# A change to a kernel

A Trainium2 kernel in Tile. Each change is traced through the code before it is run; then its result is given, and at the end why.

## The inputs

From the reference program:

~~~python
D_MODEL = 1024
BATCH = 1
SEQ = 256
DEPTH = 2
HEAD_DIM = 64
H_MLA = 8
H_MOBA = 8
MLA_WIDTH = H_MLA * HEAD_DIM
MOBA_WIDTH = H_MOBA * HEAD_DIM
D_MIX = MLA_WIDTH + MOBA_WIDTH
Q_LORA = 256
KV_LORA = 128
NOPE_DIM = 64
ROPE_DIM = 32
V_DIM = HEAD_DIM
QK_DIM = NOPE_DIM + ROPE_DIM
ROPE_THETA = 10000.0
MOBA_BLOCK = 256
MOBA_TOPK = 3
Q_BLOCK = 128
MOBA_Q_CHUNK = 64
N_BUCKETS = 32
REL_MAX_DIST = 4096
EPS = 1e-6
IN_SPLITS = (Q_LORA, KV_LORA, ROPE_DIM, MLA_WIDTH, MOBA_WIDTH, MOBA_WIDTH, MOBA_WIDTH, MOBA_WIDTH)
IN_OFFSETS = (Q_LORA,
              Q_LORA + KV_LORA,
              Q_LORA + KV_LORA + ROPE_DIM,
              Q_LORA + KV_LORA + ROPE_DIM + MLA_WIDTH,
              Q_LORA + KV_LORA + ROPE_DIM + MLA_WIDTH + MOBA_WIDTH,
              Q_LORA + KV_LORA + ROPE_DIM + MLA_WIDTH + 2 * MOBA_WIDTH,
              Q_LORA + KV_LORA + ROPE_DIM + MLA_WIDTH + 3 * MOBA_WIDTH)
kernel_name = "hybrid_mla_moba_adaln_block"
def setup_inputs(seed: int = 0) -> dict:
    key = jax.random.key(seed)
    ks = jax.random.split(key, 20)
    f32 = jnp.float32
    nrm = lambda k, shape, s: jax.random.normal(k, shape, f32) * s
    return {
        "x": nrm(ks[0], (BATCH, SEQ, D_MODEL), 1.0),
        "c": nrm(ks[1], (BATCH, D_MODEL), 1.0),
        "positions": jnp.broadcast_to(jnp.arange(SEQ, dtype=jnp.int32), (BATCH, SEQ)),
        "norm_g": 1.0 + nrm(ks[2], (DEPTH, D_MODEL), 0.05),
        "w_ada": nrm(ks[3], (DEPTH, D_MODEL, 3 * D_MODEL), 0.5 * D_MODEL ** -0.5),
        "b_ada": nrm(ks[4], (DEPTH, 3 * D_MODEL), 0.01),
        "w_in": nrm(ks[5], (DEPTH, D_MODEL, D_IN), D_MODEL ** -0.5),
        "mla_q_norm_g": 1.0 + nrm(ks[6], (DEPTH, Q_LORA), 0.05),
        "mla_w_uq": nrm(ks[7], (DEPTH, Q_LORA, H_MLA * QK_DIM), Q_LORA ** -0.5),
        "mla_kv_norm_g": 1.0 + nrm(ks[8], (DEPTH, KV_LORA), 0.05),
        "mla_w_ukv": nrm(ks[9], (DEPTH, KV_LORA, H_MLA * (NOPE_DIM + V_DIM)), KV_LORA ** -0.5),
        "mla_q_g": 1.0 + nrm(ks[10], (DEPTH, QK_DIM), 0.05),
        "mla_k_g": 1.0 + nrm(ks[11], (DEPTH, QK_DIM), 0.05),
        "moba_q_g": 1.0 + nrm(ks[12], (DEPTH, HEAD_DIM), 0.05),
        "moba_k_g": 1.0 + nrm(ks[13], (DEPTH, HEAD_DIM), 0.05),
        "w_out": nrm(ks[14], (DEPTH, D_MIX, D_MODEL), D_MIX ** -0.5),
        "rel_bias": nrm(ks[15], (N_BUCKETS, H_MOBA), 0.5),
    }
def setup_inputs(seed=0):
    import zlib
    import numpy as np
    out = dict(_drawn_inputs(seed))
    spreads = {}
    factors = {'norm_g': 7.515,
     'b_ada': 8.0,
     'mla_q_norm_g': 8.0,
     'mla_kv_norm_g': 8.0,
     'mla_q_g': 8.0,
     'mla_k_g': 8.0,
     'moba_q_g': 8.0,
     'moba_k_g': 8.0,
     'rel_bias': 3.187}
    for name, (base, spread) in spreads.items():
        noise = np.random.default_rng([zlib.crc32(name.encode()), seed]).standard_normal(out[name].shape)
        drawn = base * np.exp(spread * noise) if base else spread * noise
        out[name] = __import__('jax').numpy.asarray(drawn.astype(out[name].dtype))
    for name, factor in factors.items():
        out[name] = (out[name] * factor).astype(out[name].dtype)
    return out
~~~

## The kernel

This version passes the check below. Parts that the changes do not touch are left out, as marked.

~~~python
import heapq
from types import SimpleNamespace
import numpy as np
import concourse.bass as bass
import concourse.tile as tile
from concourse import mybir
from concourse._compat import with_exitstack
from concourse.masks import make_identity
F32 = mybir.dt.float32
F32R = mybir.dt.float32r
I32 = mybir.dt.int32
AF = mybir.ActivationFunctionType
ALU = mybir.AluOpType
AX = mybir.AxisListType
PSUM = bass.MemoryType.PSUM
S = 256
NT = 2
D = 1024
KT = 8
DEPTH = 2
H = 8
HD = 64
QKD = 96
EPS = 1e-6
NEG = -1e38
MAGIC = 12582912.0
PI = 3.1415925
RAW = 3
ACC = 2
ADA = 4
SPLITS = 8
LAG = 9
SPARE = 0
FIRST_T = 2
BN = 'P'
UH = 2
HOLD = 1
AHEAD = 4
SLACK = 0.35
URGENT = 2
ADA_T = set()
BIAS = 0.75
WARM = 7
D_LAT = 1.2
D_0 = 5.9
HALVES = 12
DUMMY = 12
PERIOD = (1.4,2)
C_A, W_A = 0, 416
C_GA, C_QB, C_KB, C_VB, C_GB = 416, 928, 1440, 1952, 2464
V_NG, V_B, N_A = 0, 16, 48
V_QN, V_KN, V_MQ, V_MK, V_BQ, V_BK, N_B = 0, 4, 6, 8, 10, 12, 14
EXP_SET = "natural_log_exp_and_others"
SILU_SET = "silu_and_others"
class Clock:
    LAT = 0.22
    def __init__(self):
        self.t = {"T": 0.0, "V": 0.0, "A": 0.0, "D": 0.0}
        self.free = {}
        self.done = {}
        self.heap, self.parked, self.n = [], [], 0
        self.now, self.end, self.engine = 0.0, 0.0, None
    def charge(self, e, us):
        if self.engine not in (None, e):
            self.now = self.end + self.LAT
        self.engine = e
        self.end = self.t[e] = max(self.t[e], self.now) + us
        if us < 0.12 and e == "V":
            self.now = self.end + 0.12
    def mark(self, *keys, at=None):
        for k in keys:
            self.done[k] = self.end + self.LAT if at is None else at
    def have(self, tag, n=1):
        self.free[tag] = [0.0] * n
    def give(self, tag, n=1):
        self.free[tag].extend([self.end + self.LAT] * n)
    def take(self, tag, n=1, spare=0):
        f = self.free[tag]
        while len(f) < n + spare:
            yield lambda: len(f) >= n + spare
        f.sort()
        t = f[n - 1]
        del f[:n]
        yield t
    def until(self, *keys):
        if not all(k in self.done for k in keys):
            yield lambda: all(k in self.done for k in keys)
        yield max(self.done[k] for k in keys)
    def idle(self, e, until=None, slack=None, hold=None):
        slack = SLACK if slack is None else slack
        while self.t[e] > self.now + slack and not (until and until()) or hold and hold():
            yield max(self.t[e] - slack, self.now + 0.1)
    def start(self, gen, at=None):
        self.push(self.end if at is None else at, gen)
    def push(self, at, gen):
        heapq.heappush(self.heap, (at, self.n, gen))
        self.n += 1
    def step(self):
        assert self.heap, ([p[2].__qualname__ + " %d" % p[2].gi_frame.f_lineno for p in self.parked],
                           {k: len(v) for k, v in self.free.items()}, self.t)
        at, _, gen = heapq.heappop(self.heap)
        self.now, self.end, self.engine = at, at, None
        y = next(gen, "end")
        after = self.end + (self.LAT if self.engine else 0.0)
        if y is None:
            self.push(after, gen)
# ... lines 107 to 111 left out
    def wake(self, at):
        ready, self.parked = [p for p in self.parked if p[1]()], [p for p in self.parked if not p[1]()]
        for after, _, gen in ready:
            self.push(max(after, at), gen)
    def pump(self, limit):
        while self.heap and self.heap[0][0] <= limit:
            self.step()
    def run(self, units):
        for needs, unit in units:
            while True:
                self.pump(self.t["T"])
                t = needs()
                if t is None:
                    self.step()
                    continue
                if self.heap and self.heap[0][0] <= t:
                    self.step()
                    continue
                break
            self.now, self.end, self.engine = t, t, None
            unit()
            self.wake(t)
    def finish(self):
        while self.heap:
            self.step()
        assert not self.parked, [p[2].__qualname__ + " %d" % p[2].gi_frame.f_lineno for p in self.parked]
class Metered:
    def __init__(self, engine, name, clock):
        self._engine, self._name, self._clock = engine, name, clock
    def __getattr__(self, op):
        f = getattr(self._engine, op)
        def call(*args, **kw):
            r = f(*args, **kw)
            self._clock.charge(self._name, self._cost(op, kw["out"] if "out" in kw else args[0], args, kw))
            return r
        return call
    def _cost(self, op, out, args, kw):
        us = self._cost1(op, out, args, kw)
        return us * (2 if self._name == "T" and self._clock.t["T"] < WARM else 1)
    def _cost1(self, op, out, args, kw):
        if op == "preload_act_table_set":
            return 1.3
        n = 1
        for d in out.shape[1:]:
            n *= d
        if self._name == "T":
            if "lhsT" not in kw:
                return n / 1200.0
            if kw["lhsT"].dtype != F32:
                return n / 2400.0
            return {32: 0.04 + n / 2400.0, 64: 0.01 + n / 1200.0}.get(out.shape[0], max(0.107, n / 600.0))
        aps = sum(not isinstance(v, (int, float, str)) for k, v in kw.items() if k in ("scale", "bias", "accum_out"))
        if self._name == "A":
            return 0.07 + n / 1200.0 + 0.1 * aps
        if op == "tensor_reduce":
            n *= kw["axis"] is not None and args[1].shape[-1]
        fast = op == "tensor_scalar" and n >= 128 and args[1].space != PSUM
        scalar = op in ("tensor_scalar", "scalar_tensor_tensor") and not isinstance(args[2], float)
        return 0.07 + 0.06 * scalar + n / (1920.0 if fast else 960.0)
@with_exitstack
def trunk(ctx, tc, x, c, positions, norm_g, w_ada, b_ada, w_in, mla_q_norm_g, mla_w_uq,
# ... lines 173 to 175 left out
    pool = lambda name, bufs, **kw: ctx.enter_context(tc.tile_pool(name=name, bufs=bufs, **kw))
    ctx.enter_context(tc.manual_schedule())
    cp = pool("cp", 1)
    wp = pool("wp", 1)
    sp = pool("sp", 1)
    pp = pool("pp", 1, space=PSUM)
    dp = pool("dp", 1, space=bass.MemoryType.DRAM)
    clk = Clock()
    V, A, T, G = Metered(nc.vector, "V", clk), Metered(nc.scalar, "A", clk), Metered(nc.tensor, "T", clk), nc.gpsimd
    done, take, give, until, start, run = clk.done, clk.take, clk.give, clk.until, clk.start, clk.run
    def bank(name):
        return pp.tile([128, 512], F32, tag="ps", bufs=8, name=name)
    tmp = sp.tile([128, 1024], F32, tag="va", bufs=1, name="tmp")
    c8, rows_a, rows_b = tmp[0:8, 0:128], tmp[0:N_A, 128:256], tmp[0:N_B, 256:384]
    invf_s, pos_f = tmp[:, 384:400], tmp[:, 400:400 + NT]
# ... lines 191 to 193 left out
    pos_i = cp.tile([128, NT], I32, name="pos_i")
    xs = cp.tile([128, NT, D], F32, name="xs")
# ... lines 196 to 200 left out
    nc.scalar.dma_start(rows_a[V_NG:V_NG + 16], norm_g.rearrange("l (k p) -> (l k) p", p=128))
    for l in range(DEPTH):
        nc.scalar.dma_start(rows_a[V_B + 16 * l:V_B + 16 * l + 16], b_ada[l, 0:2 * D].rearrange("(k p) -> k p", p=128))
    ident = cp.tile([128, 128], F32, name="ident")
    make_identity(nc, ident)
    G.dma_start(invf_s, bass.AP(tensor=invf.tensor, offset=invf.offset, ap=[[0, 128], [1, 16]]))
    sel = cp.tile([128, 128], F32, name="sel")
    G.memset(sel, 0.0)
    for i in range(4):
        G.memset(sel[32 * i:32 * i + 1], 1.0)
    sel_r = cp.tile([128, 128], F32R, name="sel_r")
    G.tensor_copy(sel_r, sel)
    eps_s = cp.tile([128, 1], F32, name="eps_s")
    G.memset(eps_s, EPS)
    G.memset(rows_b, 1.0)
    G.dma_start(rows_b[V_QN:V_QN + 4], mla_q_norm_g.rearrange("l (k p) -> (l k) p", p=128))
    G.dma_start(rows_b[V_KN:V_KN + 2], mla_kv_norm_g)
    G.dma_start(rows_b[V_MQ:V_MQ + 2, 0:64], mla_q_g[:, 0:64])
    G.dma_start(rows_b[V_MK:V_MK + 2, 0:64], mla_k_g[:, 0:64])
    for i, g in enumerate((mla_q_g, mla_k_g)):
        for l in range(DEPTH):
            G.dma_start(grope[:, i, l], bass.AP(tensor=g.tensor, offset=g.offset + l * QKD + 64,
                                                ap=[[0, 128], [1, 32]]))
    for a in (0, 64):
        G.dma_start(rows_b[V_BQ:V_BQ + 2, a:a + 64], moba_q_g)
        G.dma_start(rows_b[V_BK:V_BK + 2, a:a + 64], moba_k_g)
    ones = cp.tile([128, 1], F32, name="ones")
    G.memset(ones, 1.0)
    rb_s = cp.tile([33, H], F32, name="rb_s")
    G.memset(rb_s, NEG)
    G.dma_start(rb_s[0:32], rel_bias)
    oh_s = sp.tile([33, 384], F32, tag="PT", bufs=2, name="oh_s")
    G.dma_start(oh_s, onehot)
    cmask = cp.tile([128, S], F32, name="cmask")
    G.memset(cmask, 0.0)
    G.affine_select(out=cmask, in_=cmask, pattern=[[-1, S]], compare_op=ALU.is_ge, fill=NEG,
                    base=128, channel_multiplier=1)
    ct_ps = bank("ct_ps")
    for _ in range(3):
        T.matmul(ct_ps[:, 0:128], lhsT=ident, rhs=ident, start=True, stop=True)
    T.transpose(ct_ps[:, 0:8], c8, ident[0:8, 0:8])
    cs = cp.tile([128, KT], F32, name="cs")
    A.activation(cs, ct_ps[:, 0:8], AF.Exp, scale=-1.0)
    V.tensor_scalar(cs, cs, 1.0, None, op0=ALU.add)
    V.reciprocal(cs, cs)
    V.tensor_tensor(cs, cs, ct_ps[:, 0:8], op=ALU.mult)
    crep = cp.tile([128, KT, 32], F32, name="crep")
    V.tensor_copy(crep, cs.unsqueeze(2).to_broadcast([128, KT, 32]))
    def angles():
        V.tensor_copy(pos_f, pos_i)
        V.tensor_tensor(ang, pos_f.unsqueeze(2).to_broadcast([128, NT, 16]),
                        invf_s.unsqueeze(1).to_broadcast([128, NT, 16]), op=ALU.mult)
        angf = ang.rearrange("p t f -> p (t f)")
        two_pi = 2.0 * np.pi
# ... lines 255 to 260 left out
        for i in range(2):
            V.tensor_scalar(kk[:, i], angf, float(np.float32(1.0 / two_pi)), 0.25 * i, op0=ALU.mult, op1=ALU.add)
            V.tensor_copy(rr[:, i], angf)
            yield from clk.idle("V")
        V.tensor_scalar(kk, kk, MAGIC, MAGIC, op0=ALU.add, op1=ALU.subtract)
        V.tensor_scalar(kh, kk, 1.0 / 4096.0, MAGIC, op0=ALU.mult, op1=ALU.add)
        V.tensor_scalar(kh, kh, MAGIC, 4096.0, op0=ALU.subtract, op1=ALU.mult)
        yield from clk.idle("V")
        V.tensor_tensor(kl, kk, kh, op=ALU.subtract)
        for v in parts:
            for k in (kh, kl):
                V.scalar_tensor_tensor(rr, k, -v, rr, op0=ALU.mult, op1=ALU.add)
            yield from clk.idle("V")
        V.tensor_scalar(rr[:, 1], rr[:, 1], float(np.float32(0.5 * np.pi)), None, op0=ALU.add)
        V.tensor_scalar(rr, rr, PI, -PI, op0=ALU.min, op1=ALU.max)
        clk.mark("angles")
    vec_a = cp.tile([128, N_A], F32, name="vec_a")
    vec = cp.tile([128, N_B], F32, name="vec")
    def columns(dst, src, n):
        yield from take("ps")
        p_ = bank("vec_ps")
        T.transpose(p_[:, 0:n], src, ident[0:n, 0:n])
        yield
        V.tensor_copy(dst, p_[:, 0:n])
        give("ps")
    def vectors():
        yield from columns(vec_a, rows_a, N_A)
        clk.mark("vec_a")
    rope = cp.tile([128, 2, DEPTH, NT, 2, 32], F32, name="rope")
# ... lines 290 to 307 left out
    e_d = dp.tile([H, 384], F32, name="e_d")
    def bias_tile():
# ... lines 310 to 313 left out
        e_sb = sp.tile([H, 384], F32, tag="PT", bufs=2, name="e_sb")
# ... lines 315 to 321 left out
        bias.append(cp.tile([128, H, S], F32, tag="bt", bufs=1, name="bt"))
        G.dma_start(bias[0], bass.AP(tensor=e_d.tensor, offset=e_d.offset, ap=[[1, 128], [384, H], [1, S]]))
        clk.mark("bias", at=clk.now + 8.0)
    def sooner(n, sbuf, aps):
        a = max(clk.t["A"], clk.now) + 0.07 + n / 1200.0 + 0.09 * aps
        v = max(clk.t["V"], clk.now) + 0.07 + n / (1920.0 if sbuf else 960.0) + 0.06 * aps
        return "A" if a <= v + BIAS else "V"
    def size(o):
        n = 1
        for d in o.shape[1:]:
            n *= d
        return n
    def copy(o, i):
        if sooner(size(o), i.space != PSUM, 0) == "A":
            A.copy(o, i)
        else:
            V.tensor_copy(o, i)
    def scaled(o, i, scale):
        if sooner(size(o), i.space != PSUM, 1) == "A":
            A.activation(o, i, AF.Copy, scale=scale)
        else:
            V.tensor_scalar(o, i, scale, None, op0=ALU.mult)
    def rsqrt(r, ssq, n):
        shp = list(r.shape)
        hm = sp.tile(shp, F32, tag="rs_m", bufs=12, name="rs_m")
        u = sp.tile(shp, F32, tag="rs_u", bufs=12, name="rs_u")
        A.activation(u, ssq, AF.Ln, scale=1.0 / n, bias=eps_s)
        A.activation(r, u, AF.Exp, scale=-0.5)
        V.tensor_scalar(hm, ssq, -0.5 / n, -0.5 * EPS, op0=ALU.mult, op1=ALU.add)
        def newton():
            V.tensor_tensor(u, r, r, op=ALU.mult)
            V.tensor_tensor(u, u, hm, op=ALU.mult)
            V.scalar_tensor_tensor(r, u, 1.5, r, op0=ALU.add, op1=ALU.mult)
        return newton
    def bc(ap, n):
        return ap.unsqueeze(len(ap.shape)).to_broadcast(list(ap.shape) + [n])
    def tok(t):
        return slice(t * 128, (t + 1) * 128)
    for tag, n in (("ps", 8), ("w", SPLITS), ("raw", RAW), ("ada", ADA), ("acc", ACC), ("cn", 2), ("qn", 2), ("sq", 1),
                   ("P", 4), ("PT", 1), ("qT", 0), ("kT", 1), ("va", 0), ("vb", 1), ("sg", 1), ("bqT", 1), ("bkT", 1),
                   ("bt", 1), ("ga_hi", 1), ("ga_lo", 1), ("gate", 1)):
        clk.have(tag, n)
    def load(dst, src, *keys):
        nc.sync.dma_start(dst, src)
        n = 128 * 4
        for d in dst.shape[1:]:
            n *= d
        clk.t["D"] = max(clk.t["D"], clk.now + 1.4) + n / 3.6e5
        clk.mark(*keys, at=clk.t["D"] + D_LAT)
    pieces, halves, uses = [], {}, {}
    used, hold = [0], [0]
    def plan(key, src, c0, n, ks=range(KT // 2)):
        pieces.extend((key, a, src, c0, n) for a in ks)
    early = ("raw", "raw", "raw", "ga_hi", "ga_lo", "gate", "vb", "raw", "raw", "raw", "ga_hi", "ga_lo")
    def load_piece(i):
        key, a, src, c0, n = pieces[i]
        tag = early[i] if i < len(early) else "raw"
        yield from take(tag)
        pool_ = {"raw": wp, "vb": sp}.get(tag, cp)
        raw = pool_.tile([128, 2, 512], F32, tag=tag, bufs=RAW if tag == "raw" else 1, name=f"raw_{key[0]}{key[1]}_{a}")
        load(raw[:, :, 0:n], src[a * 256:(a + 1) * 256, c0:c0 + n].rearrange("(k p) n -> p k n", p=128), ("raw", i))
        halves[key, a] = raw, tag
    def splitter():
        for i, (key, a, src, c0, n) in enumerate(pieces):
# ... lines 386 to 392 left out
            hi = wp.tile([128, 2, 512], F32R, tag="whi", bufs=SPLITS, name=f"whi_{nm}")
            lo = wp.tile([128, 2, 512], F32R, tag="wlo", bufs=SPLITS, name=f"wlo_{nm}")
# ... lines 395 to 401 left out
    def parts(i):
        return (slice(0, 1), slice(1, 2)) if i < HALVES else (slice(0, 2),)
    def split_lo(i, raw, tag):
        key, a, src, c0, n = pieces[i]
        hi, lo = halves[key, a]
        for ks in parts(i):
            yield from clk.idle("V", lambda: i <= used[0] + URGENT, None, lambda: hold[0] and i > used[0] + UH)
            V.tensor_tensor(lo[:, ks, 0:n], raw[:, ks, 0:n], hi[:, ks, 0:n].bitcast(F32), op=ALU.subtract)
        give(tag)
        clk.mark(("w", key, a))
    def piece(key, a):
        uses[key, a] += 1
        if uses[key, a] == 1:
            used[0] += 1
        return halves[key, a]
    def piece_done(key, a):
        if uses[key, a] == 4:
            give("w")
    def mm3(o, xh, xl, wh, wl, start, stop):
        T.matmul(o, lhsT=xh, rhs=wh, start=start, stop=False)
        T.matmul(o, lhsT=xh, rhs=wl, start=False, stop=False)
        T.matmul(o, lhsT=xl, rhs=wh, start=False, stop=stop)
    columns_of = {"a": (C_A, W_A), "ga": (C_GA, 512), "gb": (C_GB, 512), "bq": (C_QB, 512), "bk": (C_KB, 512),
                  "bv": (C_VB, 512)}
    names = ('bq bk bv'.split(), 'a bq ga bk gb bv'.split())
    for a in range(KT // 2):
        plan(("a", 0), w_in[0], C_A, W_A, (a,))
        plan(("ga", 0), w_in[0], C_GA, 512, (a,))
# ... lines 430 to 436 left out
    ss = [cp.tile([128, 16], F32, name=f"ss{l}") for l in range(DEPTH)]
    gate = [None, None]
    def ss_finish(l, w, ks, p_):
        n = len(ks)
        o = ss[l][:, w * 8 + ks[0]:w * 8 + ks[0] + n]
        b0 = V_B + 16 * l + w * 8 + ks[0]
        V.tensor_tensor(o, p_, vec_a[:, b0:b0 + n], op=ALU.add)
        if w == 1:
            V.scalar_tensor_tensor(o, o, 1.0, vec_a[:, V_NG + 8 * l + ks[0]:V_NG + 8 * l + ks[0] + n],
                                   op0=ALU.add, op1=ALU.mult)
        clk.mark(*(("ss", l, w, k) for k in ks))
    def rows_sum(acc, st, k0, urgent=None):
        n = st[0].shape[1]
        for k, s_ in enumerate(st, k0):
            o = acc[:, 0:n]
            if k == 0:
                V.tensor_scalar(o, s_, cs[:, k:k + 1], None, op0=ALU.mult)
            else:
                V.scalar_tensor_tensor(o, s_, cs[:, k:k + 1], o, op0=ALU.mult, op1=ALU.add)
            if k % 2:
                yield from clk.idle("V", urgent)
    def groups_sum(p_, st, k0, first=True, last=True):
        n = st[0].shape[1]
        for k, s_ in enumerate(st, k0):
            i = k % 4
            T.matmul(p_[32 * i:32 * i + 32, 0:n], lhsT=crep[:, k], rhs=s_, start=(first and k < 4), stop=(last and k >= 4))
    def acc_tile(name):
        return wp.tile([128, 256], F32, tag="acc", bufs=ACC, name=name)
    def evacuate(p_, n, name):
        ev = acc_tile(name)
        copy(ev[:, 0:n], p_[:, 0:n])
        return ev
    def ss_sums(l, w, ks, src, col):
        yield from until("vec_a")
        yield from take("ps")
        q_ = bank(f"adas{l}{ks[0]}{w}")
        for b in range(len(ks)):
            T.matmul(q_[:, b:b + 1], lhsT=src[:, b * 128:(b + 1) * 128], rhs=col, start=True, stop=True)
        give("acc")
        ss_finish(l, w, ks, q_[:, 0:len(ks)])
        give("ps")
    def load_ada(l, c0, k, nk):
        yield from take("ada")
        st = wp.tile([128, nk, 256], F32, tag="ada", bufs=ADA, name=f"ada{l}_{c0}_{k}")
        load(st, w_ada[l, k * 128:(k + nk) * 128, c0:c0 + 256].rearrange("(k p) n -> p k n", p=128), ("ada", l, c0, k))
        ada[l, c0, k] = st
    ada = {}
    def modulation(l, period):
        yield from take("gate")
        g_ = cp.tile([128, D], F32, tag="gate", bufs=1, name=f"gate{l}")
        gate[l] = g_
        load(g_, bass.AP(tensor=b_ada.tensor, offset=b_ada[l, 2 * D:].offset, ap=[[0, 128], [1, D]]), ("bg", l))
        blocks = [(l, 2, j) for j in range(4)]
        if l + 1 < DEPTH:
            blocks += [(l + 1, w, j) for j in range(4) for w in (1, 0)]
        todo = [(b, k) for b in blocks for k in range(0, KT, 2)]
        start(ada_loader(todo))
        begin = clk.now
        for i, ((m, w, j), k) in enumerate(todo):
            c0 = w * D + j * 256
            on_v = w == 1 and (m, j) not in ADA_T
            t0 = begin + i * period
            yield t0
            yield from until(("ada", m, c0, k))
            if on_v:
                if k == 0:
                    yield from take("acc")
                    acc = acc_tile(f"acc{m}{j}")
                st = [ada[m, c0, k][:, n] for n in range(2)]
                yield from rows_sum(acc, st, k, lambda t0=t0: clk.now > t0 + 2 * period)
                give("ada")
                if k == KT - 2:
                    start(ss_sums(m, 1, (2 * j, 2 * j + 1), acc, ones), clk.end + clk.LAT)
            elif k % 4:
                if k == 2:
                    yield from take("ps", spare=1)
                    p_ = bank(f"ada{m}{w}{j}")
                groups_sum(p_, [ada[m, c0, b][:, n] for b in (k - 2, k) for n in range(2)], k - 2)
                give("ada", 2)
                if k == KT - 2:
                    start(groups_out(m, w, j, p_, g_[:, j * 256:j * 256 + 256]), clk.end + clk.LAT)
    def ada_loader(todo):
        for (m, w, j), k in todo:
            yield from load_ada(m, w * D + j * 256, k, 2)
    def groups_out(l, w, j, p_, g_):
        if w < 2:
            yield from take("acc")
            ev = evacuate(p_, 256, f"ev{l}{w}{j}")
            give("ps")
            yield
            yield from ss_sums(l, w, (2 * j, 2 * j + 1), ev, sel[:, 0:1])
            return
        yield from take("acc", 2)
        hi, lo = (wp.tile([128, 256], F32R, tag="acc", bufs=ACC, name=f"ev{l}{w}{j}{e}") for e in "hl")
        copy(hi, p_[:, 0:256])
        yield
        V.tensor_tensor(lo, p_[:, 0:256], hi.bitcast(F32), op=ALU.subtract)
        yield
        for e in (hi, lo):
            T.matmul(p_[:, 0:256], lhsT=sel_r, rhs=e, start=(e is hi), stop=(e is lo))
        give("acc", 2)
        yield
        V.tensor_tensor(g_, p_[:, 0:256], g_, op=ALU.add)
        give("ps")
        clk.mark(("gate", l, j))
    h_hi = cp.tile([128, KT, S], F32R, name="h_hi")
    h_lo = cp.tile([128, KT, S], F32R, name="h_lo")
    ga = []
    def x_sq(xr, t, i, ssx):
        cs_ = slice(512 * i, 512 * i + 512)
        A.activation(xr[:, t, cs_], xs[:, t, cs_], AF.Square, accum_out=ssx[:, i:i + 1])
    def x_norm(xr, l, t, ssx):
        rx = sp.tile([128, 1], F32, tag="rx", bufs=2, name=f"rx{l}{t}")
        V.tensor_tensor(ssx[:, 0:1], ssx[:, 0:1], ssx[:, 1:2], op=ALU.add)
        newton = rsqrt(rx, ssx[:, 0:1], D)
        yield
        newton()
        for i in range(2):
            cs_ = slice(512 * i, 512 * i + 512)
            scaled(xr[:, t, cs_], xs[:, t, cs_], rx)
            clk.mark(("xr", l, t, i))
            clk.engine = None
    def h_T(xr, l, groups):
        ps_ = []
        yield from until(*(("ss", l, w, k) for w in (1, 0) for ks, _ in groups for k in ks))
        for e, (ks, ts_) in enumerate(groups):
            yield from take("ps")
            p_ = bank(f"htr{l}{ks[0]}{ts_[0]}{e}")[:, 0:len(ks) * len(ts_) * 128]
            ps_.append(p_.rearrange("p (k t) -> p k t", k=len(ks)))
            for i, k in enumerate(ks):
# ... lines 567 to 569 left out
        for e, (ks, ts_) in enumerate(groups):
            for i, k in enumerate(ks):
# ... lines 572 to 574 left out
                else:
                    V.tensor_scalar(o, o, gain, shift, op0=ALU.mult, op1=ALU.add)
        dst = lambda z, ks, ts_: z[:, ks[0]:ks[-1] + 1, ts_[0] * 128:ts_[-1] * 128 + 128]
        for e, g_ in enumerate(groups):
            copy(dst(h_hi, *g_), ps_[e])
        yield
        for e, g_ in enumerate(groups):
            V.tensor_tensor(dst(h_lo, *g_), ps_[e], dst(h_hi, *g_).bitcast(F32), op=ALU.subtract)
        give("ps", len(groups))
        clk.mark(*(("h", l, k, t) for ks, ts_ in groups for k in ks for t in ts_))
    def unit(keys, first, emit, key, a):
        def needs():
            if any(k not in done for k in keys) or (first and not clk.free["ps"]):
                return None
            t = max(done[k] for k in keys)
            return max(t, min(clk.free["ps"])) if first else t
        def go():
            if first:
                for _ in take("ps"):
                    pass
            emit(*piece(key, a))
            piece_done(key, a)
        return needs, go
    def proj_unit(name, l, o, k, t):
        n = W_A if name == "a" else 512
        key = (name, l)
        def emit(hi, lo):
            if k == 0:
                o[t] = bank(f"z{name}{l}{t}")
            mm3(o[t][:, 0:n], h_hi[:, k, tok(t)], h_lo[:, k, tok(t)], hi[:, k % 2, 0:n], lo[:, k % 2, 0:n],
                k == 0, k == KT - 1)
            if k == KT - 1:
                clk.mark((name, l, t))
        return unit((("w", key, k // 2), ("h", l, k, t)), k == 0, emit, key, k // 2)
    def gate_unit(name, l, o, k, b):
        key = (name, l)
        def emit(hi, lo):
            if k == 0:
                o[b] = bank(f"z{name}{l}{b}")
            for j in range(2):
                js = slice((2 * b + j) * 128, (2 * b + j + 1) * 128)
                oj = o[b][:, j * S:(j + 1) * S]
                T.matmul(oj, lhsT=hi[:, k % 2, js], rhs=h_hi[:, k], start=(k == 0 and j == 0), stop=False)
                T.matmul(oj, lhsT=hi[:, k % 2, js], rhs=h_lo[:, k], start=False, stop=False)
                T.matmul(oj, lhsT=lo[:, k % 2, js], rhs=h_hi[:, k], start=False, stop=(k == KT - 1 and j == 1))
            if k == KT - 1:
                clk.mark((name, l, b))
        return unit((("w", key, k // 2), ("h", l, k, 0), ("h", l, k, 1)), k == 0, emit, key, k // 2)
    def layer(l):
        L = SimpleNamespace()
# ... lines 625 to 627 left out
        def load_u():
# ... lines 629 to 631 left out
            if l == 0:
                L.uq = [sp.tile([128, 768], F32, tag=tag, bufs=1, name=f"uq{l}{tag}") for tag in uqT]
            else:
                u_ = sp.tile([128, 2, 768], F32, tag=uqT[0], bufs=1, name=f"uq{l}")
# ... lines 636 to 638 left out
            L.ukv = sp.tile([128, 1024], F32, tag="vb", bufs=1, name=f"ukv{l}")
            load(L.ukv, mla_w_ukv[l], ("ukv", l))
        def own(name, t, shape):
            if t == 0:
                yield from take(name)
                L.__dict__[name] = sp.tile(shape, F32, tag=name, bufs=1, name=f"{name}{l}")
                clk.mark((name, l))
            else:
                yield from until((name, l))
        def latents(t):
            yield from until(("a", l, t), "vec")
            yield from take("cn")
            if t == 0:
                L.cT = sp.tile([128, 3, S], F32, tag="cT", bufs=1, name=f"cT{l}")
                L.kr = sp.tile([128, NT, 32], F32, tag="kr", bufs=1, name=f"kr{l}")
                L.krq = sp.tile([128, NT], F32, tag="krq", bufs=1, name=f"krq{l}")
            z = za[t]
            cn = sp.tile([128, 384], F32, tag="cn", bufs=2, name=f"cn{l}{t}")
            s2 = sp.tile([128, 2], F32, tag="s2", bufs=2, name=f"s2{l}{t}")
            r2 = sp.tile([128, 2], F32, tag="r2", bufs=2, name=f"r2{l}{t}")
# ... lines 659 to 666 left out
            sk = sp.tile([128, 32], F32, tag="sk", bufs=2, name=f"skr{l}{t}")
# ... lines 668 to 681 left out
        def rope_mul(dst, src, i, t, nh):
            tm = sp.tile([128, H, 32], F32, tag="rtm", bufs=1, name=f"rtm{l}{i}{t}")
            for o, half in ((dst, 0), (tm[:, 0:nh], 1)):
                V.tensor_tensor(o.rearrange("p h (o f) -> p h o f", o=2),
                                src[:, :, 16 * half:16 * half + 16].unsqueeze(2).to_broadcast([128, nh, 2, 16]),
                                rope[:, i, l, t, half].rearrange("p (o f) -> p o f", o=2).unsqueeze(1)
                                .to_broadcast([128, nh, 2, 16]), op=ALU.mult)
            V.tensor_tensor(dst, dst, tm[:, 0:nh], op=ALU.add)
        def heads_T(src, name, t, col):
            yield from own(name, t, [QKD, H, S])
            dst = L.__dict__[name]
# ... lines 693 to 703 left out
        def mla_q(t):
# ... lines 705 to 707 left out
            qn = sp.tile([128, H, QKD], F32, tag="qn", bufs=2, name=f"qn{l}{t}")
            sq = sp.tile([128, H, QKD], F32, tag="sq", bufs=1, name=f"sq{l}{t}")
            s8 = sp.tile([128, H], F32, tag="s8", bufs=8, name=f"s8{l}{t}")
            r8 = sp.tile([128, H], F32, tag="r8", bufs=8, name=f"r8{l}{t}")
# ... lines 712 to 740 left out
        def mla_kv(t):
# ... lines 742 to 745 left out
            kn = sp.tile([128, H, QKD], F32, tag="qn", bufs=2, name=f"kn{l}{t}")
            krr = sp.tile([128, 1, 32], F32, tag="krr", bufs=2, name=f"krr{l}{t}")
            sq = sp.tile([128, H, 64], F32, tag="cn", bufs=2, name=f"sk{l}{t}")
            s8 = sp.tile([128, H], F32, tag="s8", bufs=8, name=f"s8k{l}{t}")
            r8 = sp.tile([128, H], F32, tag="r8", bufs=8, name=f"r8k{l}{t}")
# ... lines 751 to 778 left out
        def mla():
            for t in range(NT):
                start(latents(t), clk.now)
                start(mla_q(t), clk.now)
                yield from until(("cT", l, t))
                start(mla_kv(t), clk.now)
        def gates_out():
            for i, (name, z) in enumerate((("ga", zga), ("gb", zgb))):
                yield from until((name, l, 1))
                if i == 0:
                    yield from take("sg")
                    L.sg = sp.tile([128, KT, S], F32, tag="sg", bufs=1, name=f"sg{l}")
# ... lines 791 to 802 left out
        def moba_qk(name, t):
# ... lines 804 to 808 left out
            sq = sp.tile([128, H, HD], F32, tag="sq", bufs=1, name=f"sqb{l}{t}{name}")
            A.activation(sq, zv, AF.Square)
            yield
            s8 = sp.tile([128, H], F32, tag="s8", bufs=8, name=f"s8b{l}{t}{name}")
            r8 = sp.tile([128, H], F32, tag="r8", bufs=8, name=f"r8b{l}{t}{name}")
# ... lines 814 to 820 left out
            bn = sp.tile([128, H, HD], F32, tag=BN, bufs={"P": 4, "qn": 2}[BN], name=f"bn{l}{t}{name}")
# ... lines 822 to 835 left out
        def moba_v(t):
            yield from until(("bv", l, t))
            yield from own("vb", t, [128, NT, H, HD])
            copy(L.vb[:, t], zb["bv"][t].rearrange("p (h d) -> p h d", h=H))
            give("ps")
            clk.mark(("vb", l, t))
        def attention():
            yield from until(("qT", l, 0))
            if l == 0:
                for tag in ("ga_hi", "ga_lo"):
                    yield from take(tag)
                    ga.append(cp.tile([128, 4, S], F32R, tag=tag, bufs=1, name=tag))
# ... lines 848 to 852 left out
            L.gm = sp.tile([128, 2, 4, S], F32R, tag="kT", bufs=1, name=f"gm{l}")
# ... lines 854 to 858 left out
        def g_half(n, j, t):
            if j < 4:
                return ga[n][:, j, tok(t)]
            return L.gm[:, n, j - 4, tok(t)]
        def attend(t, js):
# ... lines 864 to 871 left out
            for i, j in enumerate(js):
                P_ = sp.tile([128, 2, S], F32, tag="P", bufs=4, name=f"P{l}{t}{j}")
                sm = sp.tile([128, 2, 2], F32, tag="sm", bufs=8, name=f"sm{l}{t}{j}")
# ... lines 875 to 902 left out
        def weigh(t, j, P_, sm):
# ... lines 904 to 911 left out
            PT = sp.tile([128, 2, 2, 128], F32, tag="PT", bufs=2, name=f"PT{l}{t}{j}")
# ... lines 913 to 943 left out
        def out_unit(k, t, i):
            key = (f"o{i}", l)
            def emit(hi, lo):
                if k == 0:
                    y[t, i] = bank(f"y{l}{t}{i}")
                mm3(y[t, i], g_half(0, k, t), g_half(1, k, t), hi[:, k % 2], lo[:, k % 2], k == 0, k == KT - 1)
                if k == KT - 1:
                    clk.mark(("y", l, t, i))
                if (k, t, i) == (KT - 1, 1, 1):
                    give("kT")
            return unit((("w", key, k // 2), ("g", l, k, t)), k == 0, emit, key, k // 2)
        def out_units():
            for t, i, k0, k1 in ((0,0,0,4),(0,1,0,4),(0,0,4,8),(0,1,4,8),(1,0,0,4),(1,1,0,4),(1,0,4,8),(1,1,4,8)):
                yield from (out_unit(k, t, i) for k in range(k0, k1))
# ... lines 958 to 970 left out
        def next_x(t):
# ... lines 972 to 978 left out
            if t == 0:
                yield from take("qT")
                L.xr = sp.tile([128, NT, D], F32, tag="qT", bufs=1, name=f"xr{l + 1}")
                yield from until(("y", l, 0, HOLD))
                hold[0] += 1
            ssx = sp.tile([128, 2], F32, tag="ssx", bufs=2, name=f"ssx{l + 1}{t}")
# ... lines 985 to 990 left out
        def h_blocks(t, i):
            yield from until(("xr", l + 1, t, i))
            yield from h_T(L.xr, l + 1, [((4 * i, 4 * i + 1), (t,)), ((4 * i + 2, 4 * i + 3), (t,))])
            if (t, i) == (1, 1):
                give("qT")
            if (t, i) == (0, 1):
                hold[0] -= 1
        def proj(name):
            z = za if name == "a" else zb[name]
            return {t: [proj_unit(name, l, z, k, t) for k in range(KT)] for t in range(NT)}
        def gates(name):
            z = {"ga": zga, "gb": zgb}[name]
            return [gate_unit(name, l, z, k, b) for k in range(KT) for b in range(2)]
        def chains():
            for gen in [mla(), gates_out(), *(moba_qk(name, t) for name in ("bq", "bk") for t in range(NT)),
                        *(moba_v(t) for t in range(NT)), attention(), *(next_x(t) for t in range(NT))]:
                start(gen)
        L.__dict__.update({k: v for k, v in locals().items() if k != "L"})
        return L
    def mix(units_):
        return [u for k in range(KT) for u in (units_[0][k], units_[1][k])]
    Ls = [layer(l) for l in range(DEPTH)]
    L = Ls[0]
    st = {}
    rounds = ((0,),(1,),(2,),(3,),(4,5),(6,),(7,))
    first_tags = ((("bqT",),("bkT",)),(("bt",),("sg",)),(("kT",),("bqT",)),(("bkT",),("bt",)),(("sg",),("kT",)),(("bqT",),("bkT",)),(("bt",),("sg",)))
    def load_first(r, w):
        ks, tags = rounds[r], first_tags[r][1 - w]
        n = 128 * len(ks)
        nk = KT // len(tags)
        st[r, w] = []
        for i, tag in enumerate(tags):
            yield from take(tag)
            t_ = (cp if tag == "bt" else sp).tile([128, nk, n], F32, tag=tag, bufs=1, name=f"ada0{r}{w}{i}")
            c0 = w * D + ks[0] * 128
            for k in range(0, nk, 4):
                r0 = (i * nk + k) * 128
                load(t_[:, k:k + 4], w_ada[0, r0:r0 + 512, c0:c0 + n].rearrange("(k p) n -> p k n", p=128),
                     ("first", r, w, (i * nk + k) // 4))
            st[r, w].extend(t_[:, k] for k in range(nk))
    def sum_first(r):
        ks = rounds[r]
        m, n = len(ks), 128 * len(ks)
        if r >= LAG:
            yield from until(("ss", 0, 0, rounds[r - LAG][0]))
        yield from until(("first", r, 1, 0))
        yield from take("ps", spare=SPARE)
        p_ = bank(f"ada0{r}")
        pv = p_.rearrange("p (w n) -> p w n", w=2)
        for w in (1, 0):
            for k in (0, 4):
                yield from until(("first", r, w, k // 4))
                groups_sum(pv[:, w], st[r, w][k:k + 4], k, w == 1, w == 0)
            for tag in first_tags[r][1 - w]:
                give(tag)
        yield from take("qn")
        yield
        ev = sp.tile([128, 2, 256], F32, tag="qn", bufs=2, name=f"ev0{r}")
        copy(ev[:, :, 0:n], pv[:, :, 0:n])
        yield
        for w in range(2):
            for b in range(m):
                T.matmul(p_[:, w * m + b:w * m + b + 1], lhsT=ev[:, w, b * 128:(b + 1) * 128], rhs=sel[:, 0:1],
                         start=True, stop=True)
        give("qn")
        yield from until("vec_a")
        yield
        o = ss[0].rearrange("p (w k) -> p w k", w=2)[:, :, ks[0]:ks[0] + m]
        V.tensor_tensor(o, p_[:, 0:2 * m].rearrange("p (w k) -> p w k", w=2),
                        vec_a[:, V_B:V_B + 16].rearrange("p (w k) -> p w k", w=2)[:, :, ks[0]:ks[0] + m], op=ALU.add)
        give("ps")
        V.scalar_tensor_tensor(o[:, 1], o[:, 1], 1.0, vec_a[:, V_NG + ks[0]:V_NG + ks[0] + m], op0=ALU.add, op1=ALU.mult)
        clk.mark(*(("ss", 0, w, k) for w in range(2) for k in ks))
    def first_x():
        xr.append(sp.tile([128, NT, D], F32, tag="qT", bufs=1, name="xr0"))
        ssx = sp.tile([128, NT, 2], F32, tag="ssx", bufs=2, name="ssx0")
        rx = sp.tile([128, NT], F32, tag="rx", bufs=2, name="rx0")
        for t in range(NT):
            yield from until(("x", t))
            for i in range(2):
                x_sq(xr[0], t, i, ssx[:, t])
        V.tensor_tensor(ssx[:, :, 0], ssx[:, :, 0], ssx[:, :, 1], op=ALU.add)
        newton = rsqrt(rx, ssx[:, :, 0], D)
        yield
        newton()
        for t in range(NT):
            scaled(xr[0][:, t], xs[:, t], rx[:, t:t + 1])
        clk.mark("xr")
    def first_h():
        for ks in rounds:
            yield from until("xr", *(("ss", 0, w, k) for w in (1, 0) for k in ks))
            yield from h_T(xr[0], 0, [(ks, (0, 1))])
        give("qT")
    def loader():
        order = [(0,1),(0,0),0,(1,1),(1,0),1,2,(2,1),(2,0),3,(3,1),(3,0),4,5,(4,1),(4,0),6,7,8,(5,1),(5,0),9,10,(6,1),(6,0),11,"u",*range(12,28)] + list(range(28, len(pieces)))
        for what in order:
            if what == "u":
                yield from Ls[0].load_u()
            elif isinstance(what, int):
                yield from load_piece(what)
            else:
                yield from load_first(*what)
    def warm_up():
        yield from take("ps")
        p_ = bank("warm")
        while clk.now < DUMMY:
            T.matmul(p_[:, 0:128], lhsT=ident, rhs=ident, start=True, stop=True)
            clk.engine = None
            clk.end = clk.now
            yield clk.t["T"]
        give("ps")
    xr = []
    if DUMMY:
        start(warm_up(), 3.3)
    clk.mark(("x", 0), at=4.6)
    clk.mark(("x", 1), at=6.2)
    clk.t.update(T=3.3, V=3.9, A=3.3, D=D_0)
    clk.end = 3.3
    start(first_x())
    start(angles(), 30)
# ... lines 1111 to 1120 left out
    for ks in rounds:
        for u in (ua, ug, ub):
            run(u[2 * ks[0]:2 * ks[-1] + 2])
    for l in range(DEPTH):
        L = Ls[l]
        start(modulation(l, PERIOD[l]))
        todo = names[l]
        if l == 1:
            first = [L.proj(name) for name in todo[0:FIRST_T]]
            for t in range(NT):
                for u in first:
                    run(u[t])
            todo = todo[FIRST_T:]
# ... lines 1134 to 1140 left out
def _onehot():
    edges = np.array([23, 32, 46, 64, 91, 128, 182])
    oh = np.zeros((33, 384), np.float32)
    for i in range(384):
        d = i - 127
        b = 32 if d < 0 else d if d < 16 else 16 + int((d >= edges).sum())
        oh[b, i] = 1.0
    return oh
_INVF = np.array([1.0, 0.5623413324356079, 0.3162277638912201, 0.17782793939113617, 0.10000000149011612,
# ... lines 1150 to 1152 left out
_INS = ["x", "c", "positions", "norm_g", "w_ada", "b_ada", "w_in", "mla_q_norm_g", "mla_w_uq",
        "mla_kv_norm_g", "mla_w_ukv", "mla_q_g", "mla_k_g", "moba_q_g", "moba_k_g", "w_out", "rel_bias"]
def kernel(**inputs):
# ... lines 1156 to 1160 left out
    for name, a in given + [("onehot", _onehot()), ("invf", _INVF)]:
        arrays[f"in_{name}_dram"] = a
        args.append(nc.dram_tensor(f"in_{name}_dram", a.shape, mybir.dt.from_np(a.dtype),
                                   kind="ExternalInput").ap())
    args.append(nc.dram_tensor("out_0_dram", (1, S, D), F32, kind="ExternalOutput").ap())
# ... lines 1166 to 1170 left out
~~~

## The check

Each version is built for the chip and then run in the instruction-level simulator with its race detector on. The run must end, and the outputs must be finite and agree with the reference within bounds. A version can fail by a data race, a semaphore race, a deadlock, NaN or inf, wrong values, a read of memory that it has not written, or a refusal by the build. The simulator fills memory that was never written with NaN and refuses most reads of bytes that still belong to an earlier tile. Tile gives a tile its slot at its first write; tiles of one tag take their slots in the order in which the code first writes them, while other ready work may be reordered; a deadlock over slots is found when the kernel is built.

## Change 1, to the kernel above

~~~diff
--- before.py
+++ after.py
@@ -29,6 +29,7 @@
 ACC = 2
 ADA = 4
 SPLITS = 8
+FIRST_P = set()
 LAG = 9
 SPARE = 0
 FIRST_T = 2
@@ -55,7 +56,7 @@
 class Clock:
     LAT = 0.22
     def __init__(self):
-        self.t = {"T": 0.0, "V": 0.0, "A": 0.0, "D": 0.0}
+        self.t = {"T": 0.0, "V": 0.0, "A": 0.0, "P": 0.0, "D": 0.0}
         self.free = {}
         self.done = {}
         self.heap, self.parked, self.n = [], [], 0
@@ -154,6 +155,8 @@
         n = 1
         for d in out.shape[1:]:
             n *= d
+        if self._name == "P":
+            return 0.07 + n / 570.0
         if self._name == "T":
             if "lhsT" not in kw:
                 return n / 1200.0
@@ -181,7 +184,8 @@
     pp = pool("pp", 1, space=PSUM)
     dp = pool("dp", 1, space=bass.MemoryType.DRAM)
     clk = Clock()
-    V, A, T, G = Metered(nc.vector, "V", clk), Metered(nc.scalar, "A", clk), Metered(nc.tensor, "T", clk), nc.gpsimd
+    V, A, T = Metered(nc.vector, "V", clk), Metered(nc.scalar, "A", clk), Metered(nc.tensor, "T", clk)
+    P, G = Metered(nc.gpsimd, "P", clk), nc.gpsimd
     done, take, give, until, start, run = clk.done, clk.take, clk.give, clk.until, clk.start, clk.run
     def bank(name):
         return pp.tile([128, 512], F32, tag="ps", bufs=8, name=name)
@@ -204,12 +208,10 @@
     ident = cp.tile([128, 128], F32, name="ident")
     make_identity(nc, ident)
     G.dma_start(invf_s, bass.AP(tensor=invf.tensor, offset=invf.offset, ap=[[0, 128], [1, 16]]))
-    sel = cp.tile([128, 128], F32, name="sel")
+    sel = cp.tile([128, 1], F32, name="sel")
     G.memset(sel, 0.0)
     for i in range(4):
         G.memset(sel[32 * i:32 * i + 1], 1.0)
-    sel_r = cp.tile([128, 128], F32R, name="sel_r")
-    G.tensor_copy(sel_r, sel)
     eps_s = cp.tile([128, 1], F32, name="eps_s")
     G.memset(eps_s, EPS)
     G.memset(rows_b, 1.0)
@@ -224,7 +226,7 @@
     for a in (0, 64):
         G.dma_start(rows_b[V_BQ:V_BQ + 2, a:a + 64], moba_q_g)
         G.dma_start(rows_b[V_BK:V_BK + 2, a:a + 64], moba_k_g)
-    ones = cp.tile([128, 1], F32, name="ones")
+    ones = cp.tile([128, 128], F32, name="ones")
     G.memset(ones, 1.0)
     rb_s = cp.tile([33, H], F32, name="rb_s")
     G.memset(rb_s, NEG)
@@ -445,16 +447,12 @@
             V.scalar_tensor_tensor(o, o, 1.0, vec_a[:, V_NG + 8 * l + ks[0]:V_NG + 8 * l + ks[0] + n],
                                    op0=ALU.add, op1=ALU.mult)
         clk.mark(*(("ss", l, w, k) for k in ks))
-    def rows_sum(acc, st, k0, urgent=None):
-        n = st[0].shape[1]
+    def rows_sum(acc, st, k0):
         for k, s_ in enumerate(st, k0):
-            o = acc[:, 0:n]
             if k == 0:
-                V.tensor_scalar(o, s_, cs[:, k:k + 1], None, op0=ALU.mult)
+                P.tensor_tensor(acc, s_, cs[:, 0:1].to_broadcast(list(acc.shape)), op=ALU.mult)
             else:
-                V.scalar_tensor_tensor(o, s_, cs[:, k:k + 1], o, op0=ALU.mult, op1=ALU.add)
-            if k % 2:
-                yield from clk.idle("V", urgent)
+                P.scalar_tensor_tensor(acc, s_, cs[:, k:k + 1], acc, op0=ALU.mult, op1=ALU.add)
     def groups_sum(p_, st, k0, first=True, last=True):
         n = st[0].shape[1]
         for k, s_ in enumerate(st, k0):
@@ -462,16 +460,12 @@
             T.matmul(p_[32 * i:32 * i + 32, 0:n], lhsT=crep[:, k], rhs=s_, start=(first and k < 4), stop=(last and k >= 4))
     def acc_tile(name):
         return wp.tile([128, 256], F32, tag="acc", bufs=ACC, name=name)
-    def evacuate(p_, n, name):
-        ev = acc_tile(name)
-        copy(ev[:, 0:n], p_[:, 0:n])
-        return ev
-    def ss_sums(l, w, ks, src, col):
+    def ss_sums(l, w, ks, src):
         yield from until("vec_a")
         yield from take("ps")
         q_ = bank(f"adas{l}{ks[0]}{w}")
         for b in range(len(ks)):
-            T.matmul(q_[:, b:b + 1], lhsT=src[:, b * 128:(b + 1) * 128], rhs=col, start=True, stop=True)
+            T.matmul(q_[:, b:b + 1], lhsT=src[:, b * 128:(b + 1) * 128], rhs=ones[:, 0:1], start=True, stop=True)
         give("acc")
         ss_finish(l, w, ks, q_[:, 0:len(ks)])
         give("ps")
@@ -494,49 +488,27 @@
         begin = clk.now
         for i, ((m, w, j), k) in enumerate(todo):
             c0 = w * D + j * 256
-            on_v = w == 1 and (m, j) not in ADA_T
-            t0 = begin + i * period
-            yield t0
+            yield begin + i * period
             yield from until(("ada", m, c0, k))
-            if on_v:
-                if k == 0:
-                    yield from take("acc")
-                    acc = acc_tile(f"acc{m}{j}")
-                st = [ada[m, c0, k][:, n] for n in range(2)]
-                yield from rows_sum(acc, st, k, lambda t0=t0: clk.now > t0 + 2 * period)
-                give("ada")
-                if k == KT - 2:
-                    start(ss_sums(m, 1, (2 * j, 2 * j + 1), acc, ones), clk.end + clk.LAT)
-            elif k % 4:
-                if k == 2:
-                    yield from take("ps", spare=1)
-                    p_ = bank(f"ada{m}{w}{j}")
-                groups_sum(p_, [ada[m, c0, b][:, n] for b in (k - 2, k) for n in range(2)], k - 2)
-                give("ada", 2)
-                if k == KT - 2:
-                    start(groups_out(m, w, j, p_, g_[:, j * 256:j * 256 + 256]), clk.end + clk.LAT)
+            if k == 0:
+                yield from take("acc")
+                acc = acc_tile(f"acc{m}{w}{j}")
+            rows_sum(acc, [ada[m, c0, k][:, n] for n in range(2)], k)
+            give("ada")
+            yield
+            if k == KT - 2:
+                start(ss_sums(m, w, (2 * j, 2 * j + 1), acc) if w < 2 else
+                      gate_sums(m, j, acc, g_[:, j * 256:j * 256 + 256]), clk.now)
     def ada_loader(todo):
         for (m, w, j), k in todo:
             yield from load_ada(m, w * D + j * 256, k, 2)
-    def groups_out(l, w, j, p_, g_):
-        if w < 2:
-            yield from take("acc")
-            ev = evacuate(p_, 256, f"ev{l}{w}{j}")
-            give("ps")
-            yield
-            yield from ss_sums(l, w, (2 * j, 2 * j + 1), ev, sel[:, 0:1])
-            return
-        yield from take("acc", 2)
-        hi, lo = (wp.tile([128, 256], F32R, tag="acc", bufs=ACC, name=f"ev{l}{w}{j}{e}") for e in "hl")
-        copy(hi, p_[:, 0:256])
+    def gate_sums(l, j, acc, g_):
+        yield from take("ps")
+        q_ = bank(f"adagb{l}{j}")
+        T.matmul(q_[:, 0:256], lhsT=ones, rhs=acc, start=True, stop=True)
+        give("acc")
         yield
-        V.tensor_tensor(lo, p_[:, 0:256], hi.bitcast(F32), op=ALU.subtract)
-        yield
-        for e in (hi, lo):
-            T.matmul(p_[:, 0:256], lhsT=sel_r, rhs=e, start=(e is hi), stop=(e is lo))
-        give("acc", 2)
-        yield
-        V.tensor_tensor(g_, p_[:, 0:256], g_, op=ALU.add)
+        V.tensor_tensor(g_, q_[:, 0:256], g_, op=ALU.add)
         give("ps")
         clk.mark(("gate", l, j))
     h_hi = cp.tile([128, KT, S], F32R, name="h_hi")
@@ -1031,28 +1003,46 @@
     def sum_first(r):
         ks = rounds[r]
         m, n = len(ks), 128 * len(ks)
+        on_p = r in FIRST_P
         if r >= LAG:
             yield from until(("ss", 0, 0, rounds[r - LAG][0]))
         yield from until(("first", r, 1, 0))
+        if on_p:
+            yield from take("acc")
+            acc = acc_tile(f"acc0{r}")[:, 0:n]
+            for k in (0, 4):
+                yield from until(("first", r, 1, k // 4))
+                rows_sum(acc, st[r, 1][k:k + 4], k)
+            clk.mark(("acc", r))
+            for tag in first_tags[r][0]:
+                give(tag)
+            yield from until(("first", r, 0, 0))
         yield from take("ps", spare=SPARE)
         p_ = bank(f"ada0{r}")
         pv = p_.rearrange("p (w n) -> p w n", w=2)
-        for w in (1, 0):
+        for w in (0,) if on_p else (1, 0):
             for k in (0, 4):
                 yield from until(("first", r, w, k // 4))
-                groups_sum(pv[:, w], st[r, w][k:k + 4], k, w == 1, w == 0)
+                groups_sum(pv[:, w], st[r, w][k:k + 4], k, w == 1 or on_p, w == 0)
             for tag in first_tags[r][1 - w]:
                 give(tag)
         yield from take("qn")
         yield
+        nw = 1 if on_p else 2
         ev = sp.tile([128, 2, 256], F32, tag="qn", bufs=2, name=f"ev0{r}")
-        copy(ev[:, :, 0:n], pv[:, :, 0:n])
+        copy(ev[:, 0:nw, 0:n], pv[:, 0:nw, 0:n])
         yield
+        if on_p:
+            yield from until(("acc", r))
         for w in range(2):
             for b in range(m):
-                T.matmul(p_[:, w * m + b:w * m + b + 1], lhsT=ev[:, w, b * 128:(b + 1) * 128], rhs=sel[:, 0:1],
-                         start=True, stop=True)
+                bs = slice(b * 128, (b + 1) * 128)
+                gain_p = w == 1 and on_p
+                T.matmul(p_[:, w * m + b:w * m + b + 1], lhsT=acc[:, bs] if gain_p else ev[:, w, bs],
+                         rhs=ones[:, 0:1] if gain_p else sel, start=True, stop=True)
         give("qn")
+        if on_p:
+            give("acc")
         yield from until("vec_a")
         yield
         o = ss[0].rearrange("p (w k) -> p w k", w=2)[:, :, ks[0]:ks[0] + m]
@@ -1099,6 +1089,7 @@
             clk.end = clk.now
             yield clk.t["T"]
         give("ps")
+    clk.t["P"] = 20.0
     xr = []
     if DUMMY:
         start(warm_up(), 3.3)
~~~

### Trace

1. Hunks in order.
 - `FIRST_P = set()`: new constant.
 - `Clock.t` gains "P"; `_cost1` gains a "P" branch.
 - `P = Metered(nc.gpsimd, "P", clk)`; `G` stays the raw engine.
 - `sel` shrinks to [128,1]; `sel_r` is removed.
 - `ones` grows to [128,128].
 - `rows_sum` stops being a generator and moves from V to P.
 - `evacuate` is removed; `ss_sums` loses `col` and uses `ones[:, 0:1]`.
 - `modulation` sends every block through `rows_sum` with one "acc" slot and one "ada" give per load.
 - `groups_out` is replaced by `gate_sums`, which uses one "ps" bank.
 - `sum_first` gains an `on_p` path; `rhs=sel`.
 - `clk.t["P"] = 20.0`.

2. Clock and cost. `P.tensor_tensor(acc, ...)` passes `acc` as `args[0]`, shape [128,256], so n = 256 and the charge is 0.07 + 256/570 = 0.52 us. `charge("P", ...)` reads `self.t["P"]`, which the new dict holds. The later `clk.t.update(T=..., V=..., A=..., D=...)` leaves "P" at 20.0. No key is missing.

3. `sel`. It is zeroed over [128,1], then rows 0, 32, 64 and 96 are set to 1. The use is `rhs=sel` against `lhsT=ev[:, w, bs]`: K = 128, N = 1, out [128,1]. `groups_sum` with `crep` of 32 equal columns writes 32 identical rows per group, so picking one row in each group adds the four partial sums. The old `sel[:, 0:1]` held the same bytes.

4. `ones`. `G.memset(ones, 1.0)` fills all 128 columns before any use. `ones[:, 0:1]` serves the column sum; full `ones` as `lhsT` gives out[m, n] = sum over p of acc[p, n] on all 128 rows. Space: `sel` and `sel_r` give back about 1 KiB per partition, and `ones` takes about 0.5 KiB, so the total falls.

5. `rows_sum`, by hand, for a gate block (0,2,0). k = 0: `st` holds rows 0–127 and 128–255. The first op writes acc = s_0 * cs[:,0]; the second, with enumerate value 1, gives acc = s_1 * cs[:,1] + acc. k = 2 (middle) starts enumerate at 2 and adds chunks 2 and 3. k = 6 (last) adds chunks 6 and 7. So acc[p, n] = sum over k of cs[p,k] * w[128k+p, n], which is the intended partial product. The first write covers the whole tile, so no unwritten byte enters the sum.

6. Are the operands legal on this engine? `acc`, `s_` and `cs` are all SBUF tiles starting at partition 0; no PSUM operand appears, which matters since the Trainium skill's PSUM page says GpSimd cannot touch PSUM. `cs[:, 0:1].to_broadcast([128, 256])` is a step-0 read along the free dimension. The elementwise product uses `tensor_tensor`, which the GPSIMD page describes as running there. For `scalar_tensor_tensor` with a [P,1] scalar on GpSimd the Trainium skill does not say; nothing printed refuses it, so this stays an open point, not a fault.

7. Ordering on the Pool cores. The Trainium skill's GPSIMD page warns that consecutive Pool instructions are no barrier when one reads partitions that another core wrote. Here op k+1 reads `acc[p]` and writes `acc[p]`, the same partition, hence the same core, and Tile tracks the RAW dependency of the tile besides. `cs` comes from V, `s_` from the sync-queue DMA; both are Tile-tracked tiles. The neighbours on the Pool queue are setup memsets, setup DMAs and the `G.dma_start` pair for `e_d`/`bias`; they touch other tiles.

8. Does the shared DVE/GpSimd port create a race? It is an exclusive lock that blocks, so time changes and bytes do not.

9. Slots of "acc" (2). A block takes one at k = 0. At k = 6 it starts `ss_sums` or `gate_sums`, each of which gives one after its matmul is emitted. Block 0 takes slot 1, block 1 slot 2, block 2 parks until block 0's `give("acc")`. That give waits only on "vec_a" and a "ps" bank, never on a later acc. The old path took two acc at once for hi/lo; nothing takes two now. Gives equal takes: one each per block, 12 blocks in layer 0's call, 4 in layer 1's.

10. Slots of "ada" (4). `load_ada` takes one per (block, k); `modulation` gives one after the two P ops that read it. The old "give 2" at odd pairs is gone, and so is the hold across two loads. For 48 loads there are 48 gives. The loader follows `todo` order, as does the consumer, so slot i+4's write is emitted after slot i's last read.

11. Could "ps" run out, since `spare=1` is dropped? `ss_sums` takes one bank and gives it back in the same resumption after `take` yields its time. `gate_sums` holds one over a single timed `yield`, with no `take` or `until` inside. Neither can keep a bank while waiting for another chain, so no cycle arises. The old groups held a bank across later loads, a longer hold.

12. `gate_sums`: `T.matmul(q_[:, 0:256], lhsT=ones, rhs=acc, start=True, stop=True)` writes 1 KiB of one bank as a single closed group; V then reads one PSUM input and one SBUF input `g_`. `g_` is loaded with b_ada by the DMA that `modulation` emitted first, so b + sum is formed in place, with the DMA wait from Tile. All four quadrants are written before the read. `mark(("gate", l, j))` follows the write, as it did before.

13. Arithmetic: the old gate used an F32R hi/lo pair with `sel_r`; the new one keeps fp32 operands throughout. No rounding to a narrower type is added. `ss_finish` gets the same [128, 2] columns for w = 0 and w = 1; its gain branch depends on w, which `modulation` passes as `w`.

14. `modulation` as a generator: `rows_sum(...)` is called plainly and now returns None, with no `yield from` left on it. The bare `yield` resumes at `after`, past P's end, and `start(..., clk.now)` then evaluates `ss_sums` or `gate_sums` with the current `acc`, bound as an argument, so a later rebind of `acc` does no harm.

15. `sum_first`: `FIRST_P` is empty, so `on_p` is False, `nw` is 2, the loop runs (1, 0), and flags are `w == 1 or False` and `w == 0`, as before. `gain_p` is False, so `acc` is never evaluated. The new branch is dead.

16. Removed names: `evacuate`, `groups_out` and `sel_r` have no printed use left; left-out lines cannot be judged.

17. Weighing: slot counts, bank holds, coverage of the first write and the sums all close. The riskiest new access is the in-place `P.scalar_tensor_tensor(acc, s_, cs[:, k:k + 1], acc, ...)`; its data side is closed by the full first write in `P.tensor_tensor(acc, ...)` and by Tile's tracking of the tile's dependencies. The remaining doubt is whether the build admits that op on GpSimd. The forecast is a pass, with a build refusal as the main alternative.

Verdict before the run: it passes the check (chance of passing: 80 in 100).

### Result

The version was refused by the build.

~~~text
ValueError: I-931: Engine Pool is invalid for TensorScalarPtr instruction. Must be DVE. A scalar_tensor_tensor runs only on the Vector engine (DVE), and the compiler refuses the program. Use nc.vector.scalar_tensor_tensor
  line 104, in step: y = next(gen, "end")
  line 496, in modulation: rows_sum(acc, [ada[m, c0, k][:, n] for n in range(2)], k)
  line 455, in rows_sum: P.scalar_tensor_tensor(acc, s_, cs[:, k:k + 1], acc, op0=ALU.mult, op1=ALU.add)
  line 145, in call: r = f(*args, **kw)
~~~

## Trying a fix

I-931 refuses a `TensorScalarPtr` instruction on Engine Pool: `scalar_tensor_tensor` is Vector-only. The innermost call traces to line 455, the `else` branch of `rows_sum`, reached from `modulation` at line 496. With the first piece of a block, k = 0 passes through `P.tensor_tensor`, and enumerate value 1 reaches `P.scalar_tensor_tensor`. The change set this off by moving that line from V to P; step 6 of the trace left the operation open, and step 17 kept it as a doubt. A repair must form s_ * cs[:, k] and add it to `acc` with operations that Pool accepts. Returning to V would undo the purpose. Two `tensor_tensor` calls suffice: the product may overwrite `s_`, since each loaded chunk is read once before its give. `sum_first` shares `rows_sum`, so its dormant path is mended too.

~~~diff
--- before.py
+++ after.py
@@ -453,5 +453,6 @@
                 P.tensor_tensor(acc, s_, cs[:, 0:1].to_broadcast(list(acc.shape)), op=ALU.mult)
             else:
-                P.scalar_tensor_tensor(acc, s_, cs[:, k:k + 1], acc, op0=ALU.mult, op1=ALU.add)
+                P.tensor_tensor(s_, s_, cs[:, k:k + 1].to_broadcast(list(s_.shape)), op=ALU.mult)
+                P.tensor_tensor(acc, acc, s_, op=ALU.add)
     def groups_sum(p_, st, k0, first=True, last=True):
         n = st[0].shape[1]
~~~

The k = 0 call was already accepted with the same broadcast form, so both new calls should build. Product and add keep each partition in place, allocate no tile, and precede `give("ada")`; Tile orders the next load after them. A full block now has fifteen Pool operations instead of eight, so the modelled clock moves modulation later and reorders emission. A slot fault or another refusal in `gate_sums` could still have been hidden, but counts close, so passing is likelier. Chance of passing: 80 in 100.

The patched version passed the check.

The run confirms that the program builds and agrees with the reference; the patched version was not run on a chip. The patch cures the fault for the check and keeps the sums on Pool. It gives up the fused multiply-add and the loaded values in `s_`, which nothing printed reads again. With `FIRST_P` empty, the Pool branch of `sum_first` remains unproven. The printed code shows no other place to mend.

## Why change 1 failed

The rule comes from the build: a `scalar_tensor_tensor` is an instruction of the Vector engine alone, whatever its operands. Operands in SBUF with matching partitions do not make it legal on Pool. Before the change, `V.scalar_tensor_tensor(o, s_, cs[:, k:k + 1], o, ...)` in `rows_sum` was protected by its engine.

On a chip. The build refuses this version, so no program exists and nothing reaches a chip.

The trace in hindsight. Step 6 reached the deciding line and let it go: "nothing printed refuses it, so this stays an open point, not a fault." It settled where the operands lie, but left open whether Pool takes the instruction. The printed code gave a warning, though no proof: before the change each printed `scalar_tensor_tensor` is on `V`, and the printed calls on `G` are memsets, a copy, `affine_select` and DMAs. The k = 0 line also uses `tensor_tensor` with a broadcast rather than a scalar form. Step 17 named a build refusal of this op as the remaining doubt, yet the verdict put passing at 80 in 100.

Step 9's count holds: `blocks` has 4 gate blocks plus 8 for the next layer, so 12 in layer 0 and 4 in layer 1. The refusal came before the emission that steps 9 and 14 describe was complete; the patched version, which has the same slot and resumption code, passed. No second fault showed. Two smaller slips have no part in the refusal. Step 7's list of neighbours on the Pool queue leaves out `G.affine_select` on `cmask`, and of its `G.dma_start` pair for `e_d`/`bias` only the `bias` load is printed. Step 9 says that block 2 parks; `take` parks it only if no earlier block has given its "acc" slot back by then.

To carry over. When a change moves an op from the Vector engine to GpSimd, check that this very instruction is admitted there: a `scalar_tensor_tensor` is Vector-only, while the `tensor_tensor` multiply and add built on GpSimd here.
